# A change to a kernel

A Trainium2 kernel in Tile. Each change is traced through the code before it is run; then its result is given, and at the end why.

## The inputs

From the reference program:

~~~python
D_MODEL = 1024
BATCH = 1
SEQ = 1024
DEPTH = 2
N_HEADS_A = 8
HEAD_DIM_A = 64
KV_LATENT = 256
IDX_HEADS = 8
IDX_DIM = 64
TOPK_MAX = 256
Q_BLOCK = 128
SSM_D_INNER = 1024
SSM_HEADS = 16
SSM_HEAD_DIM = SSM_D_INNER // SSM_HEADS
SSM_GROUPS = 2
SSM_STATE = 128
SSM_CONV = 4
SSM_CHUNK = 128
SC_WIDTH = D_MODEL
SC_CONV = 3
D_FF = -(-8 * D_MODEL // (3 * 256)) * 256
EPS = 1e-6
A_SIZES = (N_HEADS_A * HEAD_DIM_A, KV_LATENT, IDX_HEADS * IDX_DIM, IDX_DIM, IDX_HEADS)
B_SIZES = (SSM_D_INNER, SSM_D_INNER + 2 * SSM_GROUPS * SSM_STATE, SSM_HEADS)
D_IN_EVEN = sum(A_SIZES) + sum(B_SIZES)
D_OUT_EVEN = N_HEADS_A * HEAD_DIM_A + SSM_D_INNER
kernel_name = "hybrid_dsa_ssd_shortconv_trunk"
_drawn_inputs = setup_inputs
def setup_inputs(seed: int = 0) -> dict:
    key = jax.random.key(seed)
    ks = jax.random.split(key, 32)
    def nrm(k, shape, fan_in):
        return jax.random.normal(k, shape, jnp.float32) * (fan_in ** -0.5)
    def gain(k, n):
        return 1.0 + 0.02 * jax.random.normal(k, (n,), jnp.float32)
    dt0 = jnp.exp(jax.random.uniform(ks[10], (SSM_HEADS,), jnp.float32, np.log(1e-3), np.log(1e-1)))
    return {
        "x": jax.random.normal(ks[0], (BATCH, SEQ, D_MODEL), jnp.float32),
        "l0_attn_norm": gain(ks[1], D_MODEL),
        "l0_in_w": nrm(ks[2], (D_MODEL, D_IN_EVEN), D_MODEL),
        "l0_kv_norm": gain(ks[3], KV_LATENT),
        "l0_w_uk": nrm(ks[4], (N_HEADS_A, HEAD_DIM_A, KV_LATENT), KV_LATENT),
        "l0_w_uv": nrm(ks[5], (N_HEADS_A, KV_LATENT, HEAD_DIM_A), KV_LATENT),
        "l0_conv_w": nrm(ks[6], (SSM_CONV, SSM_D_INNER + 2 * SSM_GROUPS * SSM_STATE), SSM_CONV),
        "l0_conv_b": 0.02 * jax.random.normal(ks[7], (SSM_D_INNER + 2 * SSM_GROUPS * SSM_STATE,), jnp.float32),
        "l0_dt_bias": dt0 + jnp.log(-jnp.expm1(-dt0)),
        "l0_A_log": jnp.log(jax.random.uniform(ks[8], (SSM_HEADS,), jnp.float32, 1.0, 16.0)),
        "l0_D": 1.0 + 0.1 * jax.random.normal(ks[9], (SSM_HEADS,), jnp.float32),
        "l0_ssm_norm": gain(ks[11], SSM_D_INNER),
        "l0_out_w": nrm(ks[12], (D_OUT_EVEN, D_MODEL), D_OUT_EVEN),
        "l0_ffn_norm": gain(ks[13], D_MODEL),
        "l0_w_gate": nrm(ks[14], (D_MODEL, D_FF), D_MODEL),
        "l0_w_up": nrm(ks[15], (D_MODEL, D_FF), D_MODEL),
        "l0_w_down": nrm(ks[16], (D_FF, D_MODEL), D_FF),
        "l1_conv_norm": gain(ks[17], D_MODEL),
        "l1_in_w": nrm(ks[18], (D_MODEL, 3 * SC_WIDTH), D_MODEL),
        "l1_conv_w": nrm(ks[19], (SC_CONV, SC_WIDTH), SC_CONV),
        "l1_out_w": nrm(ks[20], (SC_WIDTH, D_MODEL), SC_WIDTH),
        "l1_ffn_norm": gain(ks[21], D_MODEL),
        "l1_w_gate": nrm(ks[22], (D_MODEL, D_FF), D_MODEL),
        "l1_w_up": nrm(ks[23], (D_MODEL, D_FF), D_MODEL),
        "l1_w_down": nrm(ks[24], (D_FF, D_MODEL), D_FF),
        "final_norm": gain(ks[25], D_MODEL),
    }
def setup_inputs(seed=0):
    import zlib
    import numpy as np
    out = dict(_drawn_inputs(seed))
    spreads = {}
    factors = {'l0_kv_norm': 8.0,
     'l0_ssm_norm': 2.979,
     'l0_ffn_norm': 3.36,
     'l1_conv_norm': 2.775,
     'l1_ffn_norm': 5.833,
     'final_norm': 2.805}
    for name, (base, spread) in spreads.items():
        noise = np.random.default_rng([zlib.crc32(name.encode()), seed]).standard_normal(out[name].shape)
        drawn = base * np.exp(spread * noise) if base else spread * noise
        out[name] = __import__('jax').numpy.asarray(drawn.astype(out[name].dtype))
    for name, factor in factors.items():
        out[name] = (out[name] * factor).astype(out[name].dtype)
    return out
~~~

## The kernel

This version passes the check below. Parts that the changes do not touch are left out, as marked.

~~~python
from contextlib import ExitStack
import concourse.bass as bass
import concourse.tile as tile
from concourse import mybir
from concourse.masks import make_identity
from concourse._compat import with_exitstack
F32 = mybir.dt.float32
F32R = mybir.dt.float32r
BF16 = mybir.dt.bfloat16
I32 = mybir.dt.int32
AF = mybir.ActivationFunctionType
ALU = mybir.AluOpType
PSUM = bass.MemoryType.PSUM
DRAM = bass.MemoryType.DRAM
P = 128
T = 1024
D = 1024
KT = D // P
HF = 512
FF = 2816
NF = FF // P
EPS = 1e-6
NH = 8
HD = 64
CKV = 256
TOPK = 256
NB = T // P
BIG = 3.0e38
NEG = -1.0e30
def f32(ap):
    return ap.bitcast(F32)
class WStream:
    def __init__(self, nc, pool, ahead):
        self.nc, self.pool, self.ahead = nc, pool, ahead
        self.specs, self.made, self.pos = [], [], 0
    def add(self, key, pieces, nk, ncol):
        self.specs.append((key, pieces, nk, ncol))
    def _emit(self, i):
        nc = self.nc
        key, pieces, nk, ncol = self.specs[i]
        raw = self.pool.tile([P, nk, ncol], F32, name=f"wr{i}", tag="wr", bufs=3)
        for off, ap in pieces:
            n = ap.shape[1]
            nc.sync.dma_start(raw[:, :, off:off + n], ap.rearrange("(k p) m -> p k m", p=P))
        hi = self.pool.tile([P, nk, ncol], F32R, name=f"wh{i}", tag="wh", bufs=4)
        lo = self.pool.tile([P, nk, ncol], F32R, name=f"wl{i}", tag="wl", bufs=4)
        nc.scalar.copy(hi, raw)
        nc.gpsimd.tensor_tensor(lo, raw, f32(hi), op=ALU.subtract)
        self.made.append((hi, lo))
    def get(self, key):
        i = self.pos
        assert self.specs[i][0] == key, (self.specs[i][0], key)
        while len(self.made) <= min(i + self.ahead, len(self.specs) - 1):
            self._emit(len(self.made))
        self.pos += 1
        r = self.made[i]
        self.made[i] = None
        return r
class Trunk:
    def __init__(self, ctx, tc, a, out):
        self.ctx, self.tc, self.nc, self.a, self.out = ctx, tc, tc.nc, a, out
        self.n = 0
        self.cp = ctx.enter_context(tc.tile_pool(name="const", bufs=1))
        self.wp = ctx.enter_context(tc.tile_pool(name="wpool", bufs=1))
        self.sp = ctx.enter_context(tc.tile_pool(name="spool", bufs=1))
        self.pp = ctx.enter_context(tc.tile_pool(name="psum", bufs=1, space=PSUM))
        self.dp = ctx.enter_context(tc.tile_pool(name="dram", bufs=1, space=DRAM))
        self.w = WStream(self.nc, self.wp, 2)
        self.tp = None
    @staticmethod
    def zip(*gens):
        gens = list(gens)
        while gens:
            for g in list(gens):
                if next(g, 0) == 0:
                    gens.remove(g)
    def uid(self, s):
        self.n += 1
        return f"{s}_{self.n}"
    def s(self, dt=F32, shape=(P, HF), nm="s"):
        return self.sp.tile(list(shape), dt, name=self.uid(nm), tag="s", bufs=self.NS)
    def t(self, dt=F32, shape=(P, HF), nm="t"):
        if self.tp is None:
            return self.s(dt, shape, nm)
        return self.tp.tile(list(shape), dt, name=self.uid(nm), tag="t", bufs=self.NT)
    def c(self, shape, dt=F32, nm="c"):
        n = self.uid(nm)
        return self.cp.tile(list(shape), dt, name=n, tag=n)
    def sm(self, shape, dt=F32, nm="sm", bufs=3):
        return self.cp.tile(list(shape), dt, name=self.uid(nm), tag=nm, bufs=bufs)
    def ps(self, nm="ps"):
        return self.pp.tile([P, HF], F32, name=self.uid(nm), tag="ps", bufs=4)
    def mm(self, nm="mm"):
        return self.pp.tile([P, HF], F32, name=self.uid(nm), tag="mm", bufs=4)
    NS = 64
    NT = 11
    TKRATE = 1.6
    def mm3(self, out, terms):
        n = len(terms)
        for i, ((ah, al), (bh, bl)) in enumerate(terms):
            self.nc.tensor.matmul(out, ah, bh, start=i == 0, stop=False)
            self.nc.tensor.matmul(out, ah, bl, start=False, stop=False)
            self.nc.tensor.matmul(out, al, bh, start=False, stop=i == n - 1)
    def tr(self, out, in_, start):
        k = in_.shape[0]
        self.nc.tensor.matmul(out, in_, self.ident[:k, :k], is_transpose=True, start=True, stop=True)
    def split(self, hi, lo, src, eng=None):
        self.nc.scalar.copy(hi, src)
        (eng or self.nc.vector).tensor_tensor(lo, src, f32(hi), op=ALU.subtract)
    def consts(self):
        nc, a = self.nc, self.a
        self.ident = self.c([P, P])
        make_identity(nc, self.ident)
        self.ones = self.c([P, P])
        nc.vector.memset(self.ones, 1.0)
        self.tri = self.c([P, P])
        nc.gpsimd.affine_select(self.tri, self.ones, pattern=[[1, P]], compare_op=ALU.is_ge,
                                fill=0.0, base=0, channel_multiplier=-1)
        self.eps = self.c([P, 1])
        nc.vector.memset(self.eps, EPS)
    def vectors(self):
        nc, a = self.nc, self.a
        rows = [("attn", a["l0_attn_norm"], 8), ("ffn0", a["l0_ffn_norm"], 8), ("conv1", a["l1_conv_norm"], 8),
                ("ffn1", a["l1_ffn_norm"], 8), ("kv", a["l0_kv_norm"], 2), ("ssm", a["l0_ssm_norm"], 8),
                ("cb", a["l0_conv_b"], 12)]
        self.vec = {}
        def load(items, n):
            st = self.s(nm="vst")
            r = 0
            for key, ap, k in items:
                nc.sync.dma_start(st[r:r + k, :P], ap)
                self.vec[key] = r
                r += k
            pt = self.ps()
            self.tr(pt[:, :n], st[:n, :P], True)
            dst = self.c([P, n])
            nc.vector.tensor_copy(dst, pt[:, :n])
            return dst
        v1 = load([(k, ap.rearrange("(k p) -> k p", p=P), n) for k, ap, n in rows], sum(r[2] for r in rows))
        self.vt = {}
        r = 0
        for k, ap, n in rows:
            self.vt[k] = v1[:, r:r + n]
            r += n
        v2 = load([("cw0", a["l0_conv_w"].rearrange("j (k p) -> (j k) p", p=P), 48),
                   ("cw1", a["l1_conv_w"].rearrange("j (k p) -> (j k) p", p=P), 24)], 72)
        self.cw0 = v2[:, 0:48].rearrange("p (j k) -> p j k", j=4)
        self.cw1 = v2[:, 48:72].rearrange("p (j k) -> p j k", j=3)
        self.Dv = self.c([P, 8])
        dsrc = a["l0_D"].rearrange("(o k two) -> two o k", two=2, o=1)
        for i in range(2):
            nc.sync.dma_start(self.Dv[64 * i:64 * i + 64], dsrc[i].to_broadcast([64, 8]))
        self.dtb = self.c([P, 16])
        nc.sync.dma_start(self.dtb, a["l0_dt_bias"].rearrange("(o k) -> o k", o=1).to_broadcast([P, 16]))
        alog = self.c([P, 16])
        nc.sync.dma_start(alog, a["l0_A_log"].rearrange("(o k) -> o k", o=1).to_broadcast([P, 16]))
        self.expA = self.c([P, 16])
        nc.scalar.activation(self.expA, alog, AF.Exp)
    def plan(self):
        a, w = self.a, self.w
        W = a["l0_in_w"]
        def cols(x, c0, n):
            return [(0, x[:, c0:c0 + n])]
# ... lines 164 to 174 left out
        O = a["l0_out_w"]
        for hf in range(2):
# ... lines 177 to 188 left out
    XO = [8, 10, 0, 1, 2, 3, 9, 11, 4, 5, 6, 7]
# ... lines 190 to 206 left out
    def gemm(self, W, h, hf, m=P):
        ps = self.mm()
        Wh, Wl = W
        self.mm3(ps[:m], [((Wh[:, k, :], Wl[:, k, :]), h[k][hf]) for k in range(Wh.shape[1])])
        return ps
    def first_norm(self):
        nc, a = self.nc, self.a
        x = a["x"].rearrange("o t d -> (o t) d")
        h = [[None, None] for _ in range(KT)]
        for hf in range(2):
            xt = []
            ssq = self.sm([P, 4, 2], nm="ssq")
            for tb in range(4):
                row = []
                r0 = (hf * 4 + tb) * P
                for dh in range(2):
                    st = self.s(nm="xt")
                    nc.sync.dma_start(st, x[r0:r0 + P, dh * HF:(dh + 1) * HF])
                    junk = self.ps()
                    nc.scalar.activation(junk, st, AF.Square, accum_out=ssq[:, tb, dh:dh + 1])
                    row.append(st)
                xt.append(row)
            tot = self.sm([P, 4], nm="tot")
            nc.vector.tensor_add(tot, ssq[:, :, 0], ssq[:, :, 1])
            nc.scalar.activation(tot, tot, AF.Sqrt, bias=self.eps, scale=1.0 / D)
            rs = self.sm([P, 4], nm="rs")
            nc.vector.reciprocal(rs, tot)
            for tb in range(4):
                for dh in range(2):
                    nc.vector.tensor_scalar(xt[tb][dh], xt[tb][dh], rs[:, tb:tb + 1], None, op0=ALU.mult)
            for k in range(KT):
                pt = self.ps()
                for tb in range(4):
                    self.tr(pt[:, tb * P:(tb + 1) * P], xt[tb][k // 4][:, (k % 4) * P:(k % 4 + 1) * P], tb == 0)
                hi, lo = self.s(F32R, nm="hh"), self.s(F32R, nm="hl")
                wv = self.vt["attn"][:, k:k + 1]
                nc.scalar.activation(hi, pt, AF.Identity, scale=wv)
                nc.vector.scalar_tensor_tensor(lo, pt, wv, f32(hi), op0=ALU.mult, op1=ALU.subtract)
                h[k][hf] = (hi, lo)
        return h
    def misc(self, h):
        nc = self.nc
        W = self.w.get("misc")
        self.kd = []
        self.iw = self.c([P, NB, 8])
        self.dt = self.c([P, NB, 16])
        for hf in range(2):
            ps = self.gemm(W, h, hf, 88)
            kH, kL = self.s(F32R, nm="kH"), self.s(F32R, nm="kL")
            m = self.t(nm="misc")
            nc.scalar.copy(m[:88], ps[:88])
            nc.scalar.copy(kH[0:64], ps[0:64])
            nc.vector.tensor_tensor(kL[0:64], ps[0:64], f32(kH[0:64]), op=ALU.subtract)
            nc.sync.dma_start(f32(kH[64:128]), f32(kH[0:64]))
            nc.sync.dma_start(f32(kL[64:128]), f32(kL[0:64]))
            self.kd.append((kH, kL))
            pt = self.ps()
            for tb in range(4):
                self.tr(pt[:, tb * 88:(tb + 1) * 88], m[:88, tb * P:(tb + 1) * P], tb == 0)
            pv = pt[:, :352].rearrange("p (b c) -> p b c", c=88)
            nc.vector.tensor_scalar(self.iw[:, hf * 4:hf * 4 + 4], pv[:, :, 64:72], 8.0 ** -0.5, None, op0=ALU.mult)
            nc.vector.tensor_tensor(self.dt[:, hf * 4:hf * 4 + 4], pv[:, :, 72:88],
                                    self.dtb.unsqueeze(1).to_broadcast([P, 4, 16]), op=ALU.add)
    def stack(self, ps):
        nc = self.nc
        E, O, L = self.s(F32R, nm="stE"), self.s(F32R, nm="stO"), self.t(F32R, nm="stL")
        nc.scalar.copy(E[0:64], ps[0:64])
        nc.scalar.copy(O[64:128], ps[64:128])
        nc.vector.tensor_tensor(L[0:64], ps[0:64], f32(E[0:64]), op=ALU.subtract)
        nc.vector.tensor_tensor(L[64:128], ps[64:128], f32(O[64:128]), op=ALU.subtract)
        nc.sync.dma_start(f32(E[64:128]), f32(L[0:64]))
        nc.sync.dma_start(f32(O[0:64]), f32(L[64:128]))
        return E, O
    OFF = [sum((i + 1) * P for i in range(b)) for b in range(NB + 1)]
    def scores(self, h):
        nc = self.nc
        for j in range(4):
            W = self.w.get(("iq", j))
# ... lines 285 to 306 left out
    def blk(self, b):
        return self.sc[:, self.OFF[b]:self.OFF[b + 1]]
    def causal_fill(self, b, fill):
        d = self.sc[:, self.OFF[b] + b * P:self.OFF[b + 1]]
        self.nc.gpsimd.affine_select(d, d, pattern=[[-1, P]], compare_op=ALU.is_ge, fill=fill,
                                     base=0, channel_multiplier=1)
    def mslot(self, b):
        key = b if b in (7, 3) else max(b, 6 - b)
        if key not in self.mtile:
            self.mtile[key] = self.s(BF16, (P, T), nm="mask")
        n = (b + 1) * P
        return self.mtile[key][:, :n] if b == key else self.mtile[key][:, T - n:]
    def topk(self):
# ... lines 320 to 350 left out
        for bs, (cnt, kk, sgn, m) in zip(sets, st):
# ... lines 352 to 354 left out
            for i, b in enumerate(bs):
                n = (b + 1) * P
                X = self.blk(b)
# ... lines 358 to 363 left out
                pre = self.scp.tile([P, T], F32, name=self.uid("pre"), tag="pre", bufs=1)
# ... lines 365 to 374 left out
    def count(self, x, thr, op, out):
        n = x.shape[1]
        junk = self.junk[self.njunk % len(self.junk)]
        self.njunk += 1
        self.nc.vector.tensor_scalar(junk[:, :n], x, thr, 0.0, op0=op, op1=ALU.add, accum_out=out)
# ... lines 380 to 401 left out
    def dt_stage(self):
        nc = self.nc
        S = [P, P]
        x = self.dt.rearrange("p c h -> p (c h)")
        ax = self.t(shape=S)
        nc.vector.scalar_tensor_tensor(ax, x, -1.0, x, op0=ALU.mult, op1=ALU.max)
        u = self.t(shape=S)
        nc.scalar.activation(u, ax, AF.Exp, scale=-1.0)
        r = self.t(shape=S)
        nc.vector.tensor_scalar(ax, u, 2.0, None, op0=ALU.add)
        nc.vector.reciprocal(r, ax)
        z = self.t(shape=S)
        nc.vector.tensor_tensor(z, u, r, op=ALU.mult)
        nc.vector.tensor_tensor(ax, z, z, op=ALU.mult)
        nc.vector.tensor_scalar(u, ax, 1.0 / 15.0, None, op0=ALU.mult)
        for k in (13, 11, 9, 7, 5, 3):
            nc.vector.scalar_tensor_tensor(u, u, 1.0 / k, ax, op0=ALU.add, op1=ALU.mult)
        nc.vector.scalar_tensor_tensor(u, u, 1.0, z, op0=ALU.add, op1=ALU.mult)
        nc.vector.tensor_scalar(u, u, 2.0, None, op0=ALU.mult)
        nc.vector.scalar_tensor_tensor(x, x, 0.0, u, op0=ALU.max, op1=ALU.add)
        aa = self.t(shape=(P, NB, 16))
        nc.vector.scalar_tensor_tensor(aa, self.dt, -1.0, self.expA.unsqueeze(1).to_broadcast([P, NB, 16]),
                                       op0=ALU.mult, op1=ALU.mult)
        av = aa.rearrange("p c h -> p (c h)")
        pa = self.ps()
        nc.tensor.matmul(pa[:, :P], self.tri, av, start=True, stop=True)
        self.acs = self.c([P, NB, 16])
        acs = self.acs.rearrange("p c h -> p (c h)")
        nc.vector.tensor_copy(acs, pa[:, :P])
        pt = self.ps()
        nc.tensor.matmul(pt[:, :P], self.ones, av, start=True, stop=True)
        self.de = self.c([P, NB, 16])
        de = self.de.rearrange("p c h -> p (c h)")
        nc.vector.tensor_tensor(de, pt[:, :P], acs, op=ALU.subtract)
        nc.scalar.activation(de, de, AF.Exp)
        self.cd = self.c([P, NB, 16])
        nc.scalar.activation(self.cd.rearrange("p c h -> p (c h)"), pt[:, :P], AF.Exp)
        pb = self.ps()
        self.tr(pb[:, :P], acs, True)
        at = self.t(shape=S)
        nc.vector.tensor_copy(at, pb[:, :P])
        self.d_acs = self.dp.tile([P, P], F32, name="d_acs")
        nc.sync.dma_start(self.d_acs, at)
    def inproj_rest(self, h, side):
        nc = self.nc
        self.d_x = self.dp.tile([1536, T], F32, name="d_x")
        self.tail = self.c([P, 12, 3])
        self.d_z = self.dp.tile([1024, T], F32, name="d_z")
        self.d_q = [self.dp.tile([512, T], F32, name=f"d_q{i}") for i in range(2)]
        for j in self.XO:
            W = self.w.get(("xbc", j))
            for hf in range(2):
                ps = self.gemm(W, h, hf)
                r = self.s(nm="raw")
                nc.scalar.copy(r, ps)
                nc.sync.dma_start(self.d_x[j * P:(j + 1) * P, hf * HF:(hf + 1) * HF], r)
                if hf == 0:
                    nc.scalar.copy(self.tail[:, j], r[:, HF - 3:])
            side(1.0)
        for j in range(4):
            W = self.w.get(("q", j))
            for hf in range(2):
                ps = self.gemm(W, h, hf)
                hi, lo = self.s(F32R, nm="qh"), self.s(F32R, nm="ql")
                self.split(hi, lo, ps)
                for t, d in ((hi, self.d_q[0]), (lo, self.d_q[1])):
                    nc.sync.dma_start(d[j * P:(j + 1) * P, hf * HF:(hf + 1) * HF], f32(t))
            side(1.0)
        ck = [[None, None], [None, None]]
        for j in range(2):
            W = self.w.get(("ckv", j))
            for hf in range(2):
                ps = self.gemm(W, h, hf)
                r = self.s(nm="ckv")
                nc.scalar.copy(r, ps)
                ck[j][hf] = r
            side(1.0)
        while side(9.0):
            pass
        self.dt_stage()
        self.xbc = [{j: self.xbc_conv(j, 0) for j in self.XO}]
        for j in range(8):
            W = self.w.get(("z", j))
            for hf in range(2):
                ps = self.gemm(W, h, hf)
                r = self.s(nm="zs")
                nc.scalar.activation(r, ps, AF.Silu)
                nc.sync.dma_start(self.d_z[j * P:(j + 1) * P, hf * HF:(hf + 1) * HF], r)
        return ck
    def conv(self, acc, src, w, K, tail):
        nc = self.nc
        for s in range(1, K):
            wk = w[:, K - 1 - s]
            nc.vector.scalar_tensor_tensor(acc[:, s:], src[:, :HF - s], wk, acc[:, s:], op0=ALU.mult, op1=ALU.add)
            if tail is not None:
                nc.vector.scalar_tensor_tensor(acc[:, :s], tail[:, K - 1 - s:], wk, acc[:, :s],
                                               op0=ALU.mult, op1=ALU.add)
    def xbc_conv(self, j, hf):
        nc = self.nc
        r = self.t(nm="xraw")
        nc.sync.dma_start(r, self.d_x[j * P:(j + 1) * P, hf * HF:(hf + 1) * HF])
        acc = self.s(nm="xbc")
        nc.scalar.activation(acc, r, AF.Identity, bias=self.vt["cb"][:, j:j + 1], scale=self.cw0[:, 3, j:j + 1])
        self.conv(acc, r, self.cw0[:, :, j:j + 1], 4, self.tail[:, j] if hf else None)
        nc.scalar.activation(acc, acc, AF.Silu)
        return acc
    def ssd(self):
        self.yb = [[None, None] for _ in range(KT)]
        prev = [None, None]
        q1, q2 = [], []
        for c in range(NB):
            for g in range(2):
                if c % 4 == 0:
                    for k in range(4 * g, 4 * g + 4):
                        self.yb[k][c // 4] = (self.s(F32R, nm="ybh"), self.s(F32R, nm="ybl"))
                if q2:
                    self.ssd_c(*q2.pop(0))
                q1.append(self.ssd_a(g, c, self.xbc[c // 4]))
                if len(q1) > 1:
                    q2.append(self.ssd_b(prev, *q1.pop(0)))
                yield 1
        while q1 or q2:
            if q2:
                self.ssd_c(*q2.pop(0))
            if q1:
                q2.append(self.ssd_b(prev, *q1.pop(0)))
            yield 1
    @staticmethod
    def v8(ap):
        return ap.rearrange("p (h x) -> p h x", h=8)
    @staticmethod
    def v4(ap):
        return ap.rearrange("p (h x) -> p h x", h=4)
    def b8(self, tl, g, c):
        return tl[:, c, g * 8:g * 8 + 8].unsqueeze(2).to_broadcast([P, 8, 64])
    def ssd_a(self, g, c, xbc):
        nc, v4, v8 = self.nc, self.v4, self.v8
        cs = slice((c % 4) * P, (c % 4 + 1) * P)
        mm = nc.tensor.matmul
        B, C = xbc[8 + g], xbc[10 + g]
        xs = [xbc[4 * g + j][:, cs] for j in range(4)]
        r0 = c * 16 + g * 8
        pc = self.ps()
        mm(pc[:, :P], B[:, cs], C[:, cs], start=True, stop=True)
        cbm = self.sm([P, P], nm="cbm", bufs=3)
        nc.vector.tensor_tensor(cbm, pc[:, :P], self.tri, op=ALU.mult)
        M = []
        for q in range(2):
            L = self.s(nm="L")
            nc.sync.dma_start(v4(L), self.d_acs[r0 + 4 * q:r0 + 4 * q + 4].unsqueeze(0).to_broadcast([P, 4, P]))
            nc.gpsimd.tensor_tensor(v4(L), v4(L), self.acs[:, c, g * 8 + 4 * q:g * 8 + 4 * q + 4].unsqueeze(2)
                                    .to_broadcast([P, 4, P]), op=ALU.subtract)
            nc.scalar.activation(L, L, AF.Relu, scale=-1.0)
            nc.scalar.activation(L, L, AF.Exp, scale=-1.0)
            nc.vector.tensor_tensor(v4(L), v4(L), cbm.unsqueeze(1).to_broadcast([P, 4, P]), op=ALU.mult)
            M.append(L)
        px = self.ps()
        for j in range(4):
            self.tr(px[:, j * P:(j + 1) * P], xs[j], j == 0)
        xd = self.s(nm="xdt")
        nc.vector.tensor_tensor(v8(xd), v8(px), self.b8(self.dt, g, c), op=ALU.mult)
        sd = self.s(nm="sd")
        for j in range(4):
            nc.gpsimd.tensor_scalar(sd[:, j * P:(j + 1) * P], xs[j], self.Dv[:, g * 4 + j:g * 4 + j + 1], None,
                                    op0=ALU.mult)
        bt = xw = None
        if c < NB - 1:
            pb = self.ps()
            self.tr(pb[:, :P], B[:, cs], True)
            bt = self.sm([P, P], nm="bt", bufs=3)
            nc.scalar.copy(bt, pb[:, :P])
            xw = self.s(nm="xw")
            nc.gpsimd.tensor_tensor(v8(xw), v8(xd), self.b8(self.de, g, c), op=ALU.mult)
        EB = None
        if c > 0:
            EB = self.t(nm="EB")
            for e in range(2):
                nc.sync.dma_start(v4(EB)[64 * e:64 * e + 64],
                                  self.d_acs[r0:r0 + 8].rearrange("(j two) l -> two j l", two=2)[e]
                                  .unsqueeze(0).to_broadcast([64, 4, P]))
            nc.scalar.activation(EB, EB, AF.Exp)
        return g, c, C, M, xd, sd, bt, xw, EB
    def ssd_b(self, states, g, c, C, M, xd, sd, bt, xw, EB):
        nc, v4, v8 = self.nc, self.v4, self.v8
        cs = slice((c % 4) * P, (c % 4 + 1) * P)
        cl = slice(c * P, (c + 1) * P)
        mm = nc.tensor.matmul
        prev = states[g]
        py = self.mm()
        for h in range(8):
            mm(py[64 * (h % 2):64 * (h % 2) + 64, (h // 2) * P:(h // 2 + 1) * P], xd[:, h * HD:(h + 1) * HD],
               M[h // 4][:, (h % 4) * P:(h % 4 + 1) * P], start=True, stop=True)
        y = self.s(nm="y")
        if c > 0:
            po = self.mm()
            for j in range(4):
                js = slice(j * P, (j + 1) * P)
                mm(po[:, js], prev[:, js], C[:, cs], start=True, stop=True)
            nc.vector.tensor_tensor(y, po, EB, op=ALU.mult)
            nc.vector.tensor_tensor(sd, sd, y, op=ALU.add)
        nc.vector.tensor_tensor(y, py, sd, op=ALU.add)
        if c < NB - 1:
            pst = self.mm()
            mm(pst, bt, xw, start=True, stop=True)
            new = self.s(nm="st")
            if prev is None:
                nc.scalar.copy(new, pst)
            else:
                nc.gpsimd.tensor_tensor(v8(new), v8(prev), self.b8(self.cd, g, c), op=ALU.mult)
                nc.vector.tensor_tensor(new, pst, new, op=ALU.add)
            states[g] = new
        zs = self.t(nm="zsc")
        nc.sync.dma_start(v4(zs), self.d_z[g * 512:(g + 1) * 512, cl].rearrange("(j p) l -> p j l", p=P))
        nc.vector.tensor_tensor(y, y, zs, op=ALU.mult)
        nc.scalar.activation(zs, y, AF.Square)
        nc.vector.tensor_tensor(zs[:, :256], zs[:, :256], zs[:, 256:], op=ALU.add)
        nc.vector.tensor_tensor(zs[:, :P], zs[:, :P], zs[:, P:256], op=ALU.add)
        return g, c, y, zs
    def ssd_c(self, g, c, y, zs):
        nc, v4 = self.nc, self.v4
        cs = slice((c % 4) * P, (c % 4 + 1) * P)
        pn = self.ps()
        nc.tensor.matmul(pn[:, :P], self.ones, zs[:, :P], start=True, stop=True)
        rt = self.sm([P, P], nm="rt", bufs=3)
        nc.scalar.activation(rt, pn[:, :P], AF.Ln, bias=self.eps, scale=1.0 / 512)
        nc.scalar.activation(rt, rt, AF.Exp, scale=-0.5)
        nc.vector.tensor_tensor(v4(y), v4(y), rt.unsqueeze(1).to_broadcast([P, 4, P]), op=ALU.mult)
        for j in range(4):
            k = g * 4 + j
            hi, lo = self.yb[k][c // 4]
# ... lines 632 to 635 left out
    def outproj_b(self, hf):
        nc = self.nc
        x = self.a["x"].rearrange("o t d -> (o t) d")
        for j in range(8):
            Wh, Wl = self.w.get(("ob", hf, j))
            ps = self.mm()
            xt = self.s(nm="xt2")
            nc.sync.dma_start(xt.rearrange("p (b d) -> p b d", b=4),
                              x[hf * HF:(hf + 1) * HF, j * P:(j + 1) * P].rearrange("(b p) d -> p b d", p=P))
            for tb in range(4):
                nc.tensor.matmul(ps[:, tb * P:(tb + 1) * P], xt[:, tb * P:(tb + 1) * P], self.ident,
                                 is_transpose=True, start=tb == 0, stop=False)
            for k in range(KT):
                yh, yl = self.yb[k][hf]
                nc.tensor.matmul(ps, Wh[:, k], yh, start=False, stop=False)
                nc.tensor.matmul(ps, Wh[:, k], yl, start=False, stop=False)
                nc.tensor.matmul(ps, Wl[:, k], yh, start=False, stop=k == KT - 1)
            o = self.s(nm="x1")
            nc.scalar.copy(o, ps)
            nc.sync.dma_start(self.d_x1[j * P:(j + 1) * P, hf * HF:(hf + 1) * HF], o)
            yield 1
        for k in range(KT):
            self.yb[k][hf] = None
    def kv_stage(self, ck):
        nc, a = self.nc, self.a
        cn = [[None, None], [None, None]]
        for hf in range(2):
            sq = [self.s(nm="sq") for _ in range(2)]
            for k in range(2):
                nc.scalar.activation(sq[k], ck[k][hf], AF.Square)
            nc.vector.tensor_tensor(sq[0], sq[0], sq[1], op=ALU.add)
            rb = self.rsbcast(sq[0], 1.0 / CKV)
            for k in range(2):
                cn[k][hf] = self.scale_split(ck[k][hf], rb, self.vt["kv"][:, k:k + 1])
        uk = []
        for j in range(4):
            st = self.s(nm="uk")
            nc.sync.dma_start(st[:, :CKV], a["l0_w_uk"].rearrange("h d c -> (h d) c")[j * P:(j + 1) * P])
            uk.append(st)
        wk, wv = [], []
        for k in range(2):
            pt = self.ps()
            for j in range(4):
                self.tr(pt[:, j * P:(j + 1) * P], uk[j][:, k * P:(k + 1) * P], j == 0)
            hi, lo = self.s(F32R, nm="wkh"), self.s(F32R, nm="wkl")
            self.split(hi, lo, pt)
            wk.append((hi, lo))
            st = self.s(nm="uv")
            nc.sync.dma_start(st.rearrange("p (h d) -> p h d", h=8),
                              a["l0_w_uv"].rearrange("h c d -> c h d")[k * P:(k + 1) * P])
            hi, lo = self.s(F32R, nm="wvh"), self.s(F32R, nm="wvl")
            self.split(hi, lo, st)
            wv.append((hi, lo))
        self.d_k = [self.dp.tile([512, T], F32, name=f"d_k{i}") for i in range(2)]
        for j in range(4):
            js = slice(j * P, (j + 1) * P)
            for hf in range(2):
                ps = self.ps()
                self.mm3(ps, [((wk[k][0][:, js], wk[k][1][:, js]), cn[k][hf]) for k in range(2)])
                hi, lo = self.s(F32R, nm="kh"), self.s(F32R, nm="kl")
                self.split(hi, lo, ps)
                for t, d in ((hi, self.d_k[0]), (lo, self.d_k[1])):
                    nc.sync.dma_start(d[js, hf * HF:(hf + 1) * HF], f32(t))
        self.d_v = [self.dp.tile([T, 512], F32, name=f"d_v{i}") for i in range(2)]
        for sb in range(NB):
            ss = slice((sb % 4) * P, (sb % 4 + 1) * P)
            ps = self.ps()
            self.mm3(ps, [((cn[k][sb // 4][0][:, ss], cn[k][sb // 4][1][:, ss]), wv[k]) for k in range(2)])
            hi, lo = self.s(F32R, nm="vh"), self.s(F32R, nm="vl")
            self.split(hi, lo, ps)
            for t, d in ((hi, self.d_v[0]), (lo, self.d_v[1])):
                nc.sync.dma_start(d[sb * P:(sb + 1) * P], f32(t))
    def rsbcast(self, sq, scale):
        nc = self.nc
        ps = self.ps()
        nc.tensor.matmul(ps, self.ones, sq, start=True, stop=True)
        nc.scalar.activation(sq, ps, AF.Sqrt, bias=self.eps, scale=scale)
        nc.vector.reciprocal(sq, sq)
        return sq
    def scale_split(self, x, rb, wv):
        nc = self.nc
        tmp = self.t(nm="xn")
        nc.vector.tensor_tensor(tmp, x, rb, op=ALU.mult)
        hi, lo = self.s(F32R, nm="hh"), self.s(F32R, nm="hl")
        nc.scalar.activation(hi, tmp, AF.Identity, scale=wv)
        nc.vector.scalar_tensor_tensor(lo, tmp, wv, f32(hi), op0=ALU.mult, op1=ALU.subtract)
        return hi, lo
    def attention(self):
        nc = self.nc
        self.v = []
        for sb in range(NB):
            pair = []
            for d in self.d_v:
                t = self.s(F32R, nm="v")
                nc.sync.dma_start(f32(t), d[sb * P:(sb + 1) * P])
                pair.append(t)
            self.v.append(pair)
        self.ya = []
        d_rs = self.dp.tile([NH, NB, P], F32, name="d_rs")
        pend = None
        for hp in range(4):
            raw = [self.s(nm="oraw") for _ in range(2)]
            rsb = [self.t(nm="rsb") for _ in range(2)]
            for e in range(2):
                h = 2 * hp + e
                hd = self.head_load(h)
                for G in range(2):
                    pts = []
                    gens = [self.logits(h, G, hd, pts)]
                    if pend is not None:
                        gens.append(pend)
                    self.zip(*gens)
                    yield 1
                    pend = self.pv(h, G, pts, hd, raw, rsb, d_rs)
        for _ in pend:
            pass
# ... lines 752 to 755 left out
        for hf in range(2):
# ... lines 757 to 769 left out
    def logits(self, h, G, hd, pts):
        nc = self.nc
        q, kH, kL, sums = hd
        for ti in range(4):
# ... lines 774 to 795 left out
            yield 1
    def pv(self, h, G, pts, hd, raw, rsb, d_rs):
        nc = self.nc
        e = h % 2
# ... lines 800 to 828 left out
        rt = self.sm([NB, P], nm="rsT", bufs=2)
        nc.scalar.copy(rt, pr[:NB, :P])
        nc.sync.dma_start(d_rs[h], rt)
        for hf in range(2):
# ... lines 833 to 837 left out
        for hf in range(2):
# ... lines 839 to 843 left out
    def outproj_a(self):
        nc = self.nc
        self.x = [[None, None] for _ in range(KT)]
        for j in range(KT):
            for hf in range(2):
                st = self.s(nm="x")
                nc.sync.dma_start(st, self.d_x1[j * P:(j + 1) * P, hf * HF:(hf + 1) * HF])
                self.x[j][hf] = st
        U = [self.w.get(("oa", u)) for u in range(4)]
        for hf in range(2):
            for j in range(KT):
                Wh, Wl = U[j // 2]
                js = slice((j % 2) * P, (j % 2 + 1) * P)
                ps = self.mm()
                self.mm3(ps, [((Wh[:, k, js], Wl[:, k, js]), self.ya[k][hf]) for k in range(4)])
                self.resid(j, hf, ps)
    def resid(self, j, hf, ps, sq=True):
        nc = self.nc
        x = self.x[j][hf]
        nc.vector.tensor_tensor(x, ps, x, op=ALU.add)
        if sq:
            s = self.t(nm="sq")
            nc.scalar.activation(s, x, AF.Square)
            if j == 0:
                self.ssq = getattr(self, "ssq", {})
                self.ssq[hf] = s
            else:
                nc.vector.tensor_tensor(self.ssq[hf], self.ssq[hf], s, op=ALU.add)
    def norm(self, key):
        h = [[None, None] for _ in range(KT)]
        for hf in range(2):
            rb = self.rsbcast(self.ssq[hf], 1.0 / D)
            for k in range(KT):
                h[k][hf] = self.scale_split(self.x[k][hf], rb, self.vt[key][:, k:k + 1])
        return h
    def ffn(self, ly, h, chunks, final):
        nc = self.nc
        f = 0
        for ci, nf in enumerate(chunks):
            G = []
            for i in range(f, f + nf):
                Wg = self.w.get((ly, "g", i))
                Wu = self.w.get((ly, "u", i))
                row = []
                for hf in range(2):
                    pg = self.gemm(Wg, h, hf)
                    pu = self.gemm(Wu, h, hf)
                    sg = self.t(nm="sg")
                    nc.scalar.activation(sg, pg, AF.Silu)
                    nc.vector.tensor_tensor(sg, pu, sg, op=ALU.mult)
                    hi, lo = self.s(F32R, nm="gh"), self.s(F32R, nm="gl")
                    self.split(hi, lo, sg)
                    row.append((hi, lo))
                G.append(row)
            last = ci == len(chunks) - 1
            if last and final:
                self.down_final(ly, f, nf, G)
            elif last:
                U = [self.w.get((ly, "d", ci, u)) for u in range(4)]
                for hf in range(2):
                    for j in range(KT):
                        self.down(U[j // 2], j, hf, G, True)
            else:
                for u in range(4):
                    W = self.w.get((ly, "d", ci, u))
                    for j in (2 * u, 2 * u + 1):
                        for hf in range(2):
                            self.down(W, j, hf, G, False)
            f += nf
    def down(self, W, j, hf, G, sq):
        Wh, Wl = W
        js = slice((j % 2) * P, (j % 2 + 1) * P)
        ps = self.ps()
        self.mm3(ps, [((Wh[:, i, js], Wl[:, i, js]), G[i][hf]) for i in range(len(G))])
        self.resid(j, hf, ps, sq)
    def down_final(self, ly, f, nf, G):
        nc = self.nc
        U = [self.w.get((ly, "dt", i)) for i in range(f, f + nf)]
        fn = []
        for dh in range(2):
            t = self.t(nm="fn")
            nc.sync.dma_start(t, self.a["final_norm"].rearrange("(o d) -> o d", o=1)[:, dh * HF:(dh + 1) * HF]
                              .to_broadcast([P, HF]))
            fn.append(t)
        out = self.out.rearrange("o t d -> (o t) d")
        for tb in range(NB):
            hf, ts = tb // 4, slice((tb % 4) * P, (tb % 4 + 1) * P)
            pd = [self.ps(), self.ps()]
            ss = self.sm([P, 2], nm="fss", bufs=2)
            for dh in range(2):
                ds = slice(dh * HF, (dh + 1) * HF)
                for k in range(4):
                    nc.tensor.matmul(pd[dh][:, k * P:(k + 1) * P], self.x[dh * 4 + k][hf][:, ts], self.ident,
                                     is_transpose=True, start=k == 0, stop=False)
                for i in range(nf):
                    Wh, Wl = U[i]
                    gh, gl = G[i][hf]
                    nc.tensor.matmul(pd[dh], gh[:, ts], Wh[:, 0, ds], start=False, stop=False)
                    nc.tensor.matmul(pd[dh], gh[:, ts], Wl[:, 0, ds], start=False, stop=False)
                    nc.tensor.matmul(pd[dh], gl[:, ts], Wh[:, 0, ds], start=False, stop=i == nf - 1)
                jk = self.s(nm="jk")
                nc.scalar.activation(jk, pd[dh], AF.Square, accum_out=ss[:, dh:dh + 1])
            r = self.sm([P, 1], nm="fr", bufs=2)
            nc.vector.tensor_tensor(r, ss[:, 0:1], ss[:, 1:2], op=ALU.add)
            nc.scalar.activation(r, r, AF.Sqrt, bias=self.eps, scale=1.0 / D)
            nc.vector.reciprocal(r, r)
            for dh in range(2):
                o = self.s(nm="o")
                nc.vector.scalar_tensor_tensor(o, pd[dh], r, fn[dh], op0=ALU.mult, op1=ALU.mult)
                nc.sync.dma_start(out[tb * P:(tb + 1) * P, dh * HF:(dh + 1) * HF], o)
    def layer1(self, h):
        nc = self.nc
        d_x2 = self.dp.tile([D, T], F32, name="d_x2")
        for j in range(KT):
            for hf in range(2):
                nc.sync.dma_start(d_x2[j * P:(j + 1) * P, hf * HF:(hf + 1) * HF], self.x[j][hf])
        ys = []
        for j in range(KT):
            Wc, Wv, Wb = (self.w.get((n, j)) for n in ("c", "v", "b"))
            u = []
            for hf in range(2):
                pc = self.gemm(Wc, h, hf)
                pv = self.gemm(Wv, h, hf)
                s = self.s(nm="u")
                nc.scalar.copy(s, pc)
                nc.vector.tensor_tensor(s, pv, s, op=ALU.mult)
                u.append(s)
            accs = []
            for hf in range(2):
                acc = self.t(nm="cacc")
                nc.scalar.activation(acc, u[hf], AF.Copy, scale=self.cw1[:, 2, j:j + 1])
                accs.append(acc)
            for hf in range(2):
                self.conv(accs[hf], u[hf], self.cw1[:, :, j:j + 1], 3, u[0][:, HF - 2:] if hf else None)
            row = []
            for hf in range(2):
                pb = self.gemm(Wb, h, hf)
                nc.vector.tensor_tensor(accs[hf], pb, accs[hf], op=ALU.mult)
                hi, lo = self.s(F32R, nm="yh"), self.s(F32R, nm="yl")
                self.split(hi, lo, accs[hf], nc.gpsimd)
                row.append((hi, lo))
            ys.append(row)
        for j in range(KT):
            for hf in range(2):
                st = self.s(nm="x")
                nc.sync.dma_start(st, d_x2[j * P:(j + 1) * P, hf * HF:(hf + 1) * HF])
                self.x[j][hf] = st
        for j0 in (0, 4):
            U = [self.w.get(("o1", j)) for j in range(j0, j0 + 4)] if j0 else None
            if j0 == 0:
                for j in range(4):
                    W = self.w.get(("o1", j))
                    for hf in range(2):
                        self.resid(j, hf, self.gemm(W, ys, hf))
            else:
                for hf in range(2):
                    for j in range(4):
                        self.resid(4 + j, hf, self.gemm(U[j], ys, hf))
    def run(self):
        tc = self.tc
        self.plan()
        self.consts()
        self.vectors()
        scope = ExitStack()
        self.scp = scope.enter_context(tc.tile_pool(name="scores", bufs=1))
        self.sc = self.scp.tile([P, self.OFF[NB]], F32, name="sc")
        h = self.first_norm()
        self.misc(h)
        self.scores(h)
        tk = self.topk()
        left, acc = [True], [0.0]
        def side(k):
            acc[0] += k * self.TKRATE
            while left[0] and acc[0] >= 1.0:
                acc[0] -= 1.0
                if next(tk, 0) == 0:
                    left[0] = False
            return left[0]
        ck = self.inproj_rest(h, side)
        self.xbc.append({j: self.xbc_conv(j, 1) for j in self.XO})
        self.kv_stage(ck)
        del h
        scope.close()
        self.tp = self.ctx.enter_context(tc.tile_pool(name="tpool", bufs=1))
        self.d_x1 = self.dp.tile([D, T], F32, name="d_x1")
        ssd = self.ssd()
        for _ in range(11):
            next(ssd)
        self.zip(ssd, self.outproj_b(0))
        self.zip(self.outproj_b(1))
        self.zip(self.attention())
        self.outproj_a()
        self.ffn("l0", self.norm("ffn0"), self.CH0, False)
        self.layer1(self.norm("conv1"))
        self.ffn("l1", self.norm("ffn1"), self.CH1, True)
@with_exitstack
def trunk_kernel(ctx: ExitStack, tc: tile.TileContext, args: dict, out: bass.AP):
    Trunk(ctx, tc, args, out).run()
_INS = ["x", "l0_attn_norm", "l0_in_w", "l0_kv_norm", "l0_w_uk", "l0_w_uv", "l0_conv_w", "l0_conv_b",
        "l0_dt_bias", "l0_A_log", "l0_D", "l0_ssm_norm", "l0_out_w", "l0_ffn_norm", "l0_w_gate",
        "l0_w_up", "l0_w_down", "l1_conv_norm", "l1_in_w", "l1_conv_w", "l1_out_w", "l1_ffn_norm",
        "l1_w_gate", "l1_w_up", "l1_w_down", "final_norm"]
_OUTS = [((1, 1024, 1024), "float32")]
def kernel(**inputs):
    import numpy as _np
    import concourse.bacc as _bacc
    import concourse.tile as _tile
    from concourse import mybir as _mybir
    from concourse.bass_utils import run_bass_kernel_spmd as _run
    nc = _bacc.Bacc("TRN2", target_bir_lowering=False, num_devices=1)
    arrays, args = {}, {}
    for name in _INS:
        v = _np.ascontiguousarray(inputs[name])
        arrays[f"in_{name}_dram"] = v
        args[name] = nc.dram_tensor(f"in_{name}_dram", v.shape, _mybir.dt.from_np(v.dtype), kind="ExternalInput").ap()
    shape, dtype = _OUTS[0]
    out = nc.dram_tensor("out_0_dram", shape, _mybir.dt.from_np(_np.dtype(dtype)), kind="ExternalOutput").ap()
# ... lines 1061 to 1065 left out
~~~

## The check

Each version is built for the chip and then run in the instruction-level simulator with its race detector on. The run must end, and the outputs must be finite and agree with the reference within bounds. A version can fail by a data race, a semaphore race, a deadlock, NaN or inf, wrong values, a read of memory that it has not written, or a refusal by the build. The simulator fills memory that was never written with NaN and refuses most reads of bytes that still belong to an earlier tile. Tile gives a tile its slot at its first write; tiles of one tag take their slots in the order in which the code first writes them, while other ready work may be reordered; a deadlock over slots is found when the kernel is built. The race detector takes semaphore waits and drains, with what follows from them, as order. Queue order serves between TensorE's matmuls and transposes, except in the row-tile case below; on another engine it does not order a compute instruction's write after an earlier compute instruction's read, whatever the distance. It also counts as data races, when nothing orders them, two engines on one PSUM bank and 32-partition quadrant, reads included; two matmuls from different row tiles of one tiling mode into one bank and quadrant; and two Pool instructions in which different Q7 cores both read or both write the same 16 partitions, the cores being counted from each operand's start partition. A wait on an engine's compute instruction covers its earlier compute instructions. Most reads of SBUF or PSUM bytes last written under another tensor's name are refused, padding included.

## Change 1, to the kernel above

~~~diff
--- before.py
+++ after.py
@@ -83,6 +83,10 @@
         if self.tp is None:
             return self.s(dt, shape, nm)
         return self.tp.tile(list(shape), dt, name=self.uid(nm), tag="t", bufs=self.NT)
+    def x_(self, dt=F32, nm="x"):
+        return self.sp.tile([P, HF], dt, name=self.uid(nm), tag="x", bufs=4)
+    def r_(self, dt=F32, nm="r"):
+        return self.sp.tile([P, HF], dt, name=self.uid(nm), tag="r", bufs=3)
     def c(self, shape, dt=F32, nm="c"):
         n = self.uid(nm)
         return self.cp.tile(list(shape), dt, name=n, tag=n)
@@ -92,7 +96,7 @@
         return self.pp.tile([P, HF], F32, name=self.uid(nm), tag="ps", bufs=4)
     def mm(self, nm="mm"):
         return self.pp.tile([P, HF], F32, name=self.uid(nm), tag="mm", bufs=4)
-    NS = 64
+    NS = 58
     NT = 11
     TKRATE = 1.6
     def mm3(self, out, terms):
@@ -452,7 +456,7 @@
             W = self.w.get(("xbc", j))
             for hf in range(2):
                 ps = self.gemm(W, h, hf)
-                r = self.s(nm="raw")
+                r = self.x_(nm="raw")
                 nc.scalar.copy(r, ps)
                 nc.sync.dma_start(self.d_x[j * P:(j + 1) * P, hf * HF:(hf + 1) * HF], r)
                 if hf == 0:
@@ -462,7 +466,7 @@
             W = self.w.get(("q", j))
             for hf in range(2):
                 ps = self.gemm(W, h, hf)
-                hi, lo = self.s(F32R, nm="qh"), self.s(F32R, nm="ql")
+                hi, lo = self.x_(F32R, nm="qh"), self.x_(F32R, nm="ql")
                 self.split(hi, lo, ps)
                 for t, d in ((hi, self.d_q[0]), (lo, self.d_q[1])):
                     nc.sync.dma_start(d[j * P:(j + 1) * P, hf * HF:(hf + 1) * HF], f32(t))
@@ -479,12 +483,14 @@
         while side(9.0):
             pass
         self.dt_stage()
-        self.xbc = [{j: self.xbc_conv(j, 0) for j in self.XO}]
+        self.xbc = [{}, {}]
+        for g in range(2):
+            self.xbc_half(g, 0)
         for j in range(8):
             W = self.w.get(("z", j))
             for hf in range(2):
                 ps = self.gemm(W, h, hf)
-                r = self.s(nm="zs")
+                r = self.x_(nm="zs")
                 nc.scalar.activation(r, ps, AF.Silu)
                 nc.sync.dma_start(self.d_z[j * P:(j + 1) * P, hf * HF:(hf + 1) * HF], r)
         return ck
@@ -496,9 +502,12 @@
             if tail is not None:
                 nc.vector.scalar_tensor_tensor(acc[:, :s], tail[:, K - 1 - s:], wk, acc[:, :s],
                                                op0=ALU.mult, op1=ALU.add)
+    def xbc_half(self, g, hf):
+        for j in (8 + g, 10 + g, 4 * g, 4 * g + 1, 4 * g + 2, 4 * g + 3):
+            self.xbc[hf][j] = self.xbc_conv(j, hf)
     def xbc_conv(self, j, hf):
         nc = self.nc
-        r = self.t(nm="xraw")
+        r = self.r_(nm="xraw")
         nc.sync.dma_start(r, self.d_x[j * P:(j + 1) * P, hf * HF:(hf + 1) * HF])
         acc = self.s(nm="xbc")
         nc.scalar.activation(acc, r, AF.Identity, bias=self.vt["cb"][:, j:j + 1], scale=self.cw0[:, 3, j:j + 1])
@@ -519,6 +528,8 @@
                 q1.append(self.ssd_a(g, c, self.xbc[c // 4]))
                 if len(q1) > 1:
                     q2.append(self.ssd_b(prev, *q1.pop(0)))
+                    if q2[-1][1] == 3:
+                        self.xbc_half(q2[-1][0], 1)
                 yield 1
         while q1 or q2:
             if q2:
@@ -543,7 +554,7 @@
         r0 = c * 16 + g * 8
         pc = self.ps()
         mm(pc[:, :P], B[:, cs], C[:, cs], start=True, stop=True)
-        cbm = self.sm([P, P], nm="cbm", bufs=3)
+        cbm = self.sm([P, P], nm="cbm", bufs=2)
         nc.vector.tensor_tensor(cbm, pc[:, :P], self.tri, op=ALU.mult)
         M = []
         for q in range(2):
@@ -560,7 +571,7 @@
             self.tr(px[:, j * P:(j + 1) * P], xs[j], j == 0)
         xd = self.s(nm="xdt")
         nc.vector.tensor_tensor(v8(xd), v8(px), self.b8(self.dt, g, c), op=ALU.mult)
-        sd = self.s(nm="sd")
+        sd = self.t(nm="sd")
         for j in range(4):
             nc.gpsimd.tensor_scalar(sd[:, j * P:(j + 1) * P], xs[j], self.Dv[:, g * 4 + j:g * 4 + j + 1], None,
                                     op0=ALU.mult)
@@ -568,7 +579,7 @@
         if c < NB - 1:
             pb = self.ps()
             self.tr(pb[:, :P], B[:, cs], True)
-            bt = self.sm([P, P], nm="bt", bufs=3)
+            bt = self.sm([P, P], nm="bt", bufs=2)
             nc.scalar.copy(bt, pb[:, :P])
             xw = self.s(nm="xw")
             nc.gpsimd.tensor_tensor(v8(xw), v8(xd), self.b8(self.de, g, c), op=ALU.mult)
@@ -591,7 +602,7 @@
         for h in range(8):
             mm(py[64 * (h % 2):64 * (h % 2) + 64, (h // 2) * P:(h // 2 + 1) * P], xd[:, h * HD:(h + 1) * HD],
                M[h // 4][:, (h % 4) * P:(h % 4 + 1) * P], start=True, stop=True)
-        y = self.s(nm="y")
+        y = self.t(nm="y")
         if c > 0:
             po = self.mm()
             for j in range(4):
@@ -622,7 +633,7 @@
         cs = slice((c % 4) * P, (c % 4 + 1) * P)
         pn = self.ps()
         nc.tensor.matmul(pn[:, :P], self.ones, zs[:, :P], start=True, stop=True)
-        rt = self.sm([P, P], nm="rt", bufs=3)
+        rt = self.sm([P, P], nm="rt", bufs=2)
         nc.scalar.activation(rt, pn[:, :P], AF.Ln, bias=self.eps, scale=1.0 / 512)
         nc.scalar.activation(rt, rt, AF.Exp, scale=-0.5)
         nc.vector.tensor_tensor(v4(y), v4(y), rt.unsqueeze(1).to_broadcast([P, 4, P]), op=ALU.mult)
@@ -639,7 +650,7 @@
         for j in range(8):
             Wh, Wl = self.w.get(("ob", hf, j))
             ps = self.mm()
-            xt = self.s(nm="xt2")
+            xt = self.x_(nm="xt2")
             nc.sync.dma_start(xt.rearrange("p (b d) -> p b d", b=4),
                               x[hf * HF:(hf + 1) * HF, j * P:(j + 1) * P].rearrange("(b p) d -> p b d", p=P))
             for tb in range(4):
@@ -650,7 +661,7 @@
                 nc.tensor.matmul(ps, Wh[:, k], yh, start=False, stop=False)
                 nc.tensor.matmul(ps, Wh[:, k], yl, start=False, stop=False)
                 nc.tensor.matmul(ps, Wl[:, k], yh, start=False, stop=k == KT - 1)
-            o = self.s(nm="x1")
+            o = self.x_(nm="x1")
             nc.scalar.copy(o, ps)
             nc.sync.dma_start(self.d_x1[j * P:(j + 1) * P, hf * HF:(hf + 1) * HF], o)
             yield 1
@@ -1020,7 +1031,6 @@
                     left[0] = False
             return left[0]
         ck = self.inproj_rest(h, side)
-        self.xbc.append({j: self.xbc_conv(j, 1) for j in self.XO})
         self.kv_stage(ck)
         del h
         scope.close()
~~~

### Trace

**Step 1. The hunks in order.**
1. New helpers `x_` (tag "x", 4 bufs) and `r_` (tag "r", 3 bufs), both in `sp`, 2 KiB per tile.
2. `NS` 64 to 58: tag "s" loses six slots for the whole kernel.
3. `inproj_rest`: `raw`, `qh`, `ql`, `zs` move to "x".
4. `self.xbc` becomes `[{}, {}]`, filled by `xbc_half(g, hf)`. `xraw` moves to "r".
5. `ssd` calls `xbc_half(.., 1)` after each `ssd_b` with c == 3.
6. `cbm`, `bt`, `rt`: 3 bufs to 2. `sd`, `y`: "s" to "t".
7. `outproj_b`: `xt2`, `x1` move to "x".
8. `run` drops the eager second-half list.

**Step 2. Space.** Per partition, "s" gives back 6 x 2048 = 12288 B. The new tags take 7 x 2048 = 14336 B, and the three small tags give back 3 x 512 = 1536 B. The net is +512 B. The Trainium skill's SBUF page gives about 208 KiB usable. The printed parts are weights 44 KiB (3 + 4 + 4 tiles of 4 KiB), "s" 116, "x" and "r" 14, `tpool` 22, and constants near 10. `topk_init` and other left-out lines may add tiles, so the total cannot be formed. Nothing printed exceeds the limit.

**Step 3. Is each `xbc[1]` entry written before its read?** With (c, g) at index n = 2c + g, trip n runs `ssd_c`(n-2), `ssd_a`(n), `ssd_b`(n-1). Trip 7 runs `ssd_b` for (g=0, c=3). The returned tuple is `g, c, y, zs`, so `q2[-1][1] == 3` holds and `xbc_half(0, 1)` writes 8, 10, 0 to 3. Trip 8 calls `ssd_a(0, 4, self.xbc[1])`, which reads just those; it then runs `ssd_b`(7) and `xbc_half(1, 1)`, which writes 9, 11, 4 to 7. Trip 9 reads those. For hf = 0, both groups are filled in `inproj_rest`. The union over g is 0 to 11, as in `XO`. `tail` and `d_x` were written earlier and stay allocated. Closed.

**Step 4. The small tags.** `bt` of trip n-1 lives until `ssd_b`(n-1), which follows `ssd_a`(n), so two are live and two suffice. `cbm` dies inside `ssd_a`, and `rt` inside `ssd_c`. Closed.

**Step 5. Tag "t" in ssd.** At `ssd_b`(n-1), the live tiles are `sd` and `EB` of two trips plus `y` and `zs`, six against 11. The tag's pool is open by then, since `self.tp` is set before `self.ssd()`. `sd` is written by Pool, in SBUF from SBUF, which is legal. Closed.

**Step 6. Tag "x".** `raw` and `zs` are freed by their DMAs (`raw` for hf 0 also by the copy into `tail`), `qh` and `ql` likewise, `xt2` by its four transposes, and `x1` by its store. `qh` waits only for its partner `ql`, which four slots allow; none of the others waits for a later "x" tile. Tag "r" is freed by the conv of the same call. Closed.

**Step 7. Tag "s" in ssd, trip 11.** Suppose five masks (keys 7, 3, 6, 5, 4) wait for attention. `yb` holds 32 after `ssd_c`(9), `xbc[1]` 12, the trip-10 tuple 4 (two `M`, `xd`, `xw`), and the states 2. Trip 11 adds four, making 59. Is 59 over 58 a deadlock? The `py` matmuls of `ssd_b`(10) read `M` and `xd` of trip 10 and need only an "mm" tile. They do not depend on `xw` of trip 11, so other ready work can free two `M` tiles. No cycle here.

**Step 8. Tag "s" in the first phase.** `h` is 8 x 2 x 2 = 32. With masks 5, `ck` 4 and `xbc[0]` 12 this is 53. `kd` would make it 57. It fits 58, and the z outputs no longer use "s". `kv_stage` starts after the last use of `h`. The counts in `scores` and the attention helpers rest on left-out lines.

**Step 9. Tag "s" in layer1, untouched by the diff but printed.** `norm("conv1")` leaves `h` with 32 tiles. The old `self.x` tiles are last read by the stores to `d_x2` and are then free. Each j writes two `u` tiles and four `yh`/`yl` tiles. The `ys` tiles stay live until the ("o1", j) gemms, each of which reads all eight k.
- j = 0: 32 + 2 `u`, then 32 + 4.
- j = 5 ends at 32 + 24 = 56.
- j = 6: `u[0]` and `u[1]` make 58, which just fits. The convs finish and free both `u` (the `accs` are in "t"), giving 56. `yh`, `yl` for hf 0 make 58. `yh` for hf 1 needs a 59th slot.

With `NS = 64` the same walk reaches 60 after j = 6, then 62 with the `u` of j = 7. After those are freed, the last four tiles bring at most 64. This agrees with the old constant.

**Step 10. Can reordering free a slot at that point?** What is live is `h` and `ys`.
- A `ys` tile is freed only after `self.gemm(W, ys, hf)`. `gemm` runs `for k in range(Wh.shape[1])` over all eight k, so the accumulations for hf 1 need the hf 1 tiles of j = 6 and 7, which are first written at or after the blocked one. For hf 0, `yh` of j = 7 is behind it in the tag's order.
- An `h[k][0]` tile is freed only after the `Wb` gemm of j = 7, hf 0. Before it come `pc`, `pv` for hf 0 and `pc`, `pv` for hf 1: four tiles of tag "mm", with `bufs=4`. `pc` is released by `nc.scalar.copy(s, pc)`, and `s = self.s(nm="u")` is an "s" tile first written after the blocked `yh`. `pv` is released by a write into the same `s`. All four "mm" slots therefore stay held, and `pb` of j = 7 gets none.
- An `h[k][1]` tile needs the still later `pb` for hf 1.

The blocked `yh` waits for `h` or `ys`, both wait for later "s" tiles, and those wait for the blocked one. The cycle holds on every schedule, unlike step 7.

**Step 11. The FFN.** `x` 16 plus `h` 32 is 48, and a chunk's `G` adds 4 x nf. With 58 slots a non-last chunk holds only nf = 2 comfortably, as each `down` accumulates over all of `G`. `CH0` and `CH1` are left out, so this stays a second place of risk.

**Step 12. Weighing.** The new data flow in ssd is ordered and complete, and the new tags drain. What fails is the global cut of "s" to 58, sized for the ssd phase, while layer1 already needs 59 at j = 6. Slots are assigned while the kernel is built, so the build should find that cycle before any simulation, possibly earlier in an FFN chunk with the same class of result. A space refusal is unlikely at +512 B. The forecast is a slot deadlock.

Verdict before the run: it deadlocks (chance of passing: 4 in 100).

### Result

The version deadlocked.

~~~text
DeadlockException: Deadlock detected!
Tile gh_2005_9126 (needed by I-9128, InstTensorCopy from kernel.py::112) is waiting for a slot of tag 's' of pool 'spool' (bufs=58); all of that tag's slots are held by gh_1980_8817, gh_1985_8874, gh_1990_8943, gh_1995_9000, gh_2000_9069, gl_1981_8818, gl_1986_8875, gl_1991_8944, gl_1996_9001, gl_2001_9070, hh_1929_8654, hh_1932_8660, hh_1935_8666, hh_1938_8672, hh_1941_8678, hh_1944_8684, hh_1947_8690, hh_1950_8696, hh_1954_8706, hh_1957_8712, hh_1960_8718, hh_1963_8724, hh_1966_8730, hh_1969_8736, hh_1972_8742, hh_1975_8748, hl_1930_8655, hl_1933_8661, hl_1936_8667, hl_1939_8673, hl_1942_867 [cut]
Tile wh63_9382 (needed by I-9384, InstTensorCopy from kernel.py::47) is waiting for a slot of tag 'wh' of pool 'wpool' (bufs=4); all of that tag's slots are held by wh59_9132, wh60_9138, wh61_9258, wh62_9320.
Tile wr66_9510 (needed by I-9511, InstDMACopy from kernel.py::44) is waiting for a slot of tag 'wr' of pool 'wpool' (bufs=3); all of that tag's slots are held by wr63_9380, wr64_9442, wr65_9504.
Tile ps_2021_9324 (needed by I-9325, InstMatmult from kernel.py::105) is waiting for a slot of tag 'ps' of pool 'psum' (bufs=4); all of that tag's slots are held by ps_2017_9262, ps_2018_9276, ps_2019_9290, ps_2020_9304.
If the tiles on a line above must be live at the same time, raise bufs= for their tag or give some of them another tag.
  line 1071, in kernel: with _tile.TileContext(nc, schedule_with_timeline_sim=True) as tc:
~~~

## Trying a fix

Steps 11 and 12 name this place: the message's 58 slots are `x` 16, `h` 32 and five `gh`/`gl` pairs (its list is cut), and `gh_2005` is the sixth. A four-row chunk likely needs 64. Step 10's layer1 shortage follows. Sixty `s` plus four idle `x` supply both.

~~~diff
--- before.py
+++ after.py
@@ -86,6 +86,4 @@
     def x_(self, dt=F32, nm="x"):
         return self.sp.tile([P, HF], dt, name=self.uid(nm), tag="x", bufs=4)
-    def r_(self, dt=F32, nm="r"):
-        return self.sp.tile([P, HF], dt, name=self.uid(nm), tag="r", bufs=3)
     def c(self, shape, dt=F32, nm="c"):
         n = self.uid(nm)
@@ -97,5 +95,5 @@
     def mm(self, nm="mm"):
         return self.pp.tile([P, HF], F32, name=self.uid(nm), tag="mm", bufs=4)
-    NS = 58
+    NS = 60
     NT = 11
     TKRATE = 1.6
@@ -508,5 +506,5 @@
     def xbc_conv(self, j, hf):
         nc = self.nc
-        r = self.r_(nm="xraw")
+        r = self.x_(nm="xraw")
         nc.sync.dma_start(r, self.d_x[j * P:(j + 1) * P, hf * HF:(hf + 1) * HF])
         acc = self.s(nm="xbc")
@@ -903,5 +901,6 @@
                     nc.scalar.activation(sg, pg, AF.Silu)
                     nc.vector.tensor_tensor(sg, pu, sg, op=ALU.mult)
-                    hi, lo = self.s(F32R, nm="gh"), self.s(F32R, nm="gl")
+                    mk = self.x_ if i - f == 3 else self.s
+                    hi, lo = mk(F32R, nm="gh"), mk(F32R, nm="gl")
                     self.split(hi, lo, sg)
                     row.append((hi, lo))
@@ -976,5 +975,5 @@
                 pc = self.gemm(Wc, h, hf)
                 pv = self.gemm(Wv, h, hf)
-                s = self.s(nm="u")
+                s = self.x_(nm="u")
                 nc.scalar.copy(s, pc)
                 nc.vector.tensor_tensor(s, pv, s, op=ALU.mult)
~~~

The FFN needs 48 + 12 in "s" and four in "x". In layer1 "s" peaks at 32 + 28; with `u` in "x", the last `Wb` gemm for hf 0 frees `h` before more slots are needed. All `xraw` precede `xt2`. The big tiles again total 64, and the small tags save 1536 B, so space should hold. Both counts fit exactly; left-out chunk sizes and the unsimulated ssd order are the remaining risks. Chance of passing: 84 in 100.

The patched version passed the check.

The pass confirms that 60 "s" and four "x" slots serve every phase; the patched version was not run on a chip. It cures the shortage and keeps the smaller "s", but gives up tag "r" and two of the six slots cut. The four rows rest on the left-out `CH0`. "Frees `h`" is too wide: that gemm frees the `h[k][0]` half. The `u` hunk was not tested alone.

## Why change 1 failed

The rule, which the message states, is that tiles which must be live at the same time need that many slots, in one tag or spread over several. Reordering cannot help in the chunk: `down` sums `for i in range(len(G))`, gemms of the later chunks still read `h`, and `resid` updates `x`. Before the change `NS = 64` protected these lines, as it covered a four-row chunk exactly. The other waits in the message are consequences.

On a chip. The build stops while the instructions are being ordered, so no program exists and nothing reaches a chip.

The trace in hindsight. The forecast was right. Steps 9 and 10 decided it, on `layer1`; step 11 named the place that stopped the build, as a "second place of risk". The kind of fault is the same, but the reported spot comes earlier.

The `layer1` cycle of step 10 was not run. The patched version leaves it no room: `u` goes to "x", so "s" holds 32 + 28 = 60 after j = 6, and the hf 0 half of `h` is free before j = 7 asks for more.

Step 11 rested on the left-out `CH0`; the tile names support four rows. Steps 7 and 8 assumed what the masks and left-out helpers hold; the first run got past those phases with 58 slots, since tiles of one tag are first written in code order. Step 2's constants were an estimate, and its list of printed parts omits `sc` (18 KiB) and `pre` (4 KiB). Their pool is closed by `scope.close()` before `tpool` opens, so they do not add to its 22 KiB.

To carry over. When a change shrinks a tag shared by every phase of a kernel, count its live tiles in each phase, also those the diff does not touch, such as the FFN's `x`, `h` and `G` together. A number that fits the edited phase can starve a later one.
